# Reversed column streaming for the fp32r projection, FFN and shared-KV/query matmuls

A Trainium2 kernel in raw Bass, reviewed for correctness before it was run.

## The reference

~~~python
import math
import jax, jax.numpy as jnp
from jax import lax
import numpy as np
D_MODEL = 1024
BATCH = 1
SEQ = 1024
DEPTH = 2
CHUNK = 64
N_META = 16
N_A_LAYERS = DEPTH // 2
N_B_LAYERS = DEPTH - N_A_LAYERS
GDN_HEADS = 8
GDN_HEAD_DIM = 128
GDN_WIDTH = GDN_HEADS * GDN_HEAD_DIM
CONV_WIDTH = 4
SB_HEADS = 16
SB_HEAD_DIM = 64
SB_WIDTH = SB_HEADS * SB_HEAD_DIM
SB_BLOCK = 128
D_FF = -(-(8 * D_MODEL) // (3 * 256)) * 256
GDN_IN_COLS = 4 * GDN_WIDTH + 2 * GDN_HEADS
EPS = 1e-6
kernel_name = "yoco_gdn_stickbreaking_hybrid"
def rms_norm(x, g):
    xf = x.astype(jnp.float32)
    y = xf * lax.rsqrt(jnp.mean(xf * xf, axis=-1, keepdims=True) + EPS)
    return (y * g.astype(jnp.float32)).astype(x.dtype)
def l2_normalize(x):
    return x * lax.rsqrt(jnp.sum(x * x, axis=-1, keepdims=True) + EPS)
def causal_depthwise_conv(x, w):
    L = x.shape[1]
    xp = jnp.pad(x, ((0, 0), (CONV_WIDTH - 1, 0), (0, 0)))
    return sum(xp[:, i:i + L] * w[i] for i in range(CONV_WIDTH))
def gated_delta_chunked(q, k, v, g, beta):
    b, nh, L, dk = q.shape
    dv = v.shape[-1]
    n = L // CHUNK
    q = q.reshape(b, nh, n, CHUNK, dk) * (dk ** -0.5)
    k = k.reshape(b, nh, n, CHUNK, dk)
    v = v.reshape(b, nh, n, CHUNK, dv)
    g = g.reshape(b, nh, n, CHUNK)
    beta = beta.reshape(b, nh, n, CHUNK)
    G = jnp.cumsum(g, axis=-1)
    incl = jnp.tril(jnp.ones((CHUNK, CHUNK), dtype=bool))
    strict = jnp.tril(jnp.ones((CHUNK, CHUNK), dtype=bool), -1)
    diff = G[..., :, None] - G[..., None, :]
    decay = jnp.where(incl, jnp.exp(jnp.where(incl, diff, 0.0)), 0.0)
    kk = jnp.einsum('bhnid,bhnjd->bhnij', k, k)
    lower = jnp.eye(CHUNK, dtype=q.dtype) + jnp.where(strict, beta[..., :, None] * decay * kk, 0.0)
    rhs = jnp.concatenate([beta[..., None] * v, (beta * jnp.exp(G))[..., None] * k], axis=-1)
    sol = lax.linalg.triangular_solve(lower, rhs, left_side=True, lower=True, unit_diagonal=True)
    u_base = sol[..., :dv]
    w_corr = sol[..., dv:]
    attn = jnp.einsum('bhnid,bhnjd->bhnij', q, k) * decay
    q_dec = q * jnp.exp(G)[..., None]
    g_last = G[..., -1]
    k_dec = k * jnp.exp(g_last[..., None] - G)[..., None]
    def step(S, inp):
        u_b, w_c, a_c, qd, kd, gl = inp
        u = u_b - jnp.einsum('bhcd,bhde->bhce', w_c, S)
        o = jnp.einsum('bhcd,bhde->bhce', qd, S) + jnp.einsum('bhij,bhje->bhie', a_c, u)
        S = S * jnp.exp(gl)[..., None, None] + jnp.einsum('bhcd,bhce->bhde', kd, u)
        return S, o
    xs = tuple(jnp.moveaxis(t, 2, 0) for t in (u_base, w_corr, attn, q_dec, k_dec, g_last))
    S0 = jnp.zeros((b, nh, dk, dv), dtype=q.dtype)
    _, o = lax.scan(step, S0, xs)
    return jnp.moveaxis(o, 0, 2).reshape(b, nh, L, dv)
def gdn_mixer(h, w_in, conv_w, a_log, dt_bias, onorm_g, w_out):
    b, L, _ = h.shape
    proj = h @ w_in
    qkv = jax.nn.silu(causal_depthwise_conv(proj[..., :3 * GDN_WIDTH], conv_w)).astype(jnp.float32)
    gate = proj[..., 3 * GDN_WIDTH:4 * GDN_WIDTH].astype(jnp.float32)
    a_in = proj[..., 4 * GDN_WIDTH:4 * GDN_WIDTH + GDN_HEADS].astype(jnp.float32)
    b_in = proj[..., 4 * GDN_WIDTH + GDN_HEADS:].astype(jnp.float32)
    heads = lambda t: t.reshape(b, L, GDN_HEADS, GDN_HEAD_DIM).transpose(0, 2, 1, 3)
    q = l2_normalize(heads(qkv[..., :GDN_WIDTH]))
    k = l2_normalize(heads(qkv[..., GDN_WIDTH:2 * GDN_WIDTH]))
    v = heads(qkv[..., 2 * GDN_WIDTH:])
    g = (-jnp.exp(a_log.astype(jnp.float32)) * jax.nn.softplus(a_in + dt_bias.astype(jnp.float32))).transpose(0, 2, 1)
    beta = jax.nn.sigmoid(b_in).transpose(0, 2, 1)
    front = (-N_META) % CHUNK
    back = (-(front + L)) % CHUNK
    p4 = ((0, 0), (0, 0), (front, back), (0, 0))
    p3 = ((0, 0), (0, 0), (front, back))
    o = gated_delta_chunked(jnp.pad(q, p4), jnp.pad(k, p4), jnp.pad(v, p4), jnp.pad(g, p3), jnp.pad(beta, p3))
    o = o[:, :, front:front + L].transpose(0, 2, 1, 3)
    o = o * lax.rsqrt(jnp.mean(o * o, axis=-1, keepdims=True) + EPS) * onorm_g.astype(jnp.float32)
    o = o * jax.nn.silu(gate.reshape(b, L, GDN_HEADS, GDN_HEAD_DIM))
    return o.reshape(b, L, GDN_WIDTH).astype(h.dtype) @ w_out
def shared_kv(h, norm_g, w_kv):
    b, L, _ = h.shape
    kv = (rms_norm(h, norm_g) @ w_kv).astype(jnp.float32).reshape(b, L, 2, SB_HEADS, SB_HEAD_DIM)
    return kv[:, :, 0].transpose(0, 2, 1, 3), kv[:, :, 1].transpose(0, 2, 1, 3)
def sb_mixer(h, k_sh, v_sh, w_q, w_o):
    b, L, _ = h.shape
    q = (h @ w_q).astype(jnp.float32).reshape(b, L, SB_HEADS, SB_HEAD_DIM).transpose(0, 2, 1, 3)
    pad = (-L) % SB_BLOCK
    Lp = L + pad
    p4 = ((0, 0), (0, 0), (0, pad), (0, 0))
    q, k, v = jnp.pad(q, p4), jnp.pad(k_sh, p4), jnp.pad(v_sh, p4)
    nb = Lp // SB_BLOCK
    q_blocks = q.reshape(b, SB_HEADS, nb, SB_BLOCK, SB_HEAD_DIM).transpose(2, 0, 1, 3, 4)
    key_pos = jnp.arange(Lp)
    scale = SB_HEAD_DIM ** -0.5
    def one_block(args):
        q_blk, blk = args
        q_pos = blk * SB_BLOCK + jnp.arange(SB_BLOCK)
        visible = key_pos[None, :] < q_pos[:, None]
        z = jnp.einsum('bhqd,bhkd->bhqk', q_blk, k) * scale
        log_beta = jax.nn.log_sigmoid(z)
        log_keep = jnp.where(visible, log_beta - z, 0.0)
        log_w = log_beta + lax.cumsum(log_keep, axis=3, reverse=True) - log_keep
        w = jnp.where(visible, jnp.exp(log_w), 0.0)
        return jnp.einsum('bhqk,bhkd->bhqd', w, v)
    o = lax.map(one_block, (q_blocks, jnp.arange(nb)))
    o = o.transpose(1, 2, 0, 3, 4).reshape(b, SB_HEADS, Lp, SB_HEAD_DIM)[:, :, :L]
    o = o.transpose(0, 2, 1, 3).reshape(b, L, SB_WIDTH).astype(h.dtype)
    return o @ w_o
def swiglu(h, w_gate_up, w_down):
    gu = h @ w_gate_up
    return (jax.nn.silu(gu[..., :D_FF]) * gu[..., D_FF:]) @ w_down
def setup_inputs(seed: int = 0) -> dict:
    key = jax.random.key(seed)
    ks = jax.random.split(key, 20)
    f32 = jnp.float32
    dense = lambda k, shape, fan_in: jax.random.normal(k, shape, f32) * (fan_in ** -0.5)
    gain = lambda k, shape: 1.0 + 0.02 * jax.random.normal(k, shape, f32)
    dt = jnp.exp(jax.random.uniform(ks[5], (N_A_LAYERS, GDN_HEADS), f32, math.log(1e-3), math.log(1e-1)))
    return {
        "x": jax.random.normal(ks[0], (BATCH, SEQ, D_MODEL), f32),
        "meta_tokens": jax.random.normal(ks[1], (N_META, D_MODEL), f32),
        "gdn_norm_g": gain(ks[2], (N_A_LAYERS, D_MODEL)),
        "gdn_w_in": dense(ks[3], (N_A_LAYERS, D_MODEL, GDN_IN_COLS), D_MODEL),
        "gdn_conv_w": dense(ks[4], (N_A_LAYERS, CONV_WIDTH, 3 * GDN_WIDTH), CONV_WIDTH),
        "gdn_a_log": jnp.log(jax.random.uniform(ks[6], (N_A_LAYERS, GDN_HEADS), f32, 1.0, 16.0)),
        "gdn_dt_bias": dt + jnp.log(-jnp.expm1(-dt)),
        "gdn_onorm_g": gain(ks[7], (N_A_LAYERS, GDN_HEAD_DIM)),
        "gdn_w_out": dense(ks[8], (N_A_LAYERS, GDN_WIDTH, D_MODEL), GDN_WIDTH),
        "kv_norm_g": gain(ks[9], (D_MODEL,)),
        "w_kv": dense(ks[10], (D_MODEL, 2 * SB_WIDTH), D_MODEL),
        "sb_norm_g": gain(ks[11], (N_B_LAYERS, D_MODEL)),
        "sb_w_q": dense(ks[12], (N_B_LAYERS, D_MODEL, SB_WIDTH), D_MODEL),
        "sb_w_o": dense(ks[13], (N_B_LAYERS, SB_WIDTH, D_MODEL), SB_WIDTH),
        "ffn_norm_g": gain(ks[14], (DEPTH, D_MODEL)),
        "ffn_w_gate_up": dense(ks[15], (DEPTH, D_MODEL, 2 * D_FF), D_MODEL),
        "ffn_w_down": dense(ks[16], (DEPTH, D_FF, D_MODEL), D_FF),
        "final_norm_g": gain(ks[17], (D_MODEL,)),
    }
def reference(x, meta_tokens, gdn_norm_g, gdn_w_in, gdn_conv_w, gdn_a_log, gdn_dt_bias,
              gdn_onorm_g, gdn_w_out, kv_norm_g, w_kv, sb_norm_g, sb_w_q, sb_w_o,
              ffn_norm_g, ffn_w_gate_up, ffn_w_down, final_norm_g):
    b = x.shape[0]
    meta = jnp.broadcast_to(meta_tokens.astype(x.dtype)[None], (b, N_META, D_MODEL))
    h = jnp.concatenate([meta, x], axis=1)
    k_sh = None
    v_sh = None
    for layer in range(DEPTH):
        if layer < N_A_LAYERS:
            h = h + gdn_mixer(rms_norm(h, gdn_norm_g[layer]), gdn_w_in[layer], gdn_conv_w[layer],
                              gdn_a_log[layer], gdn_dt_bias[layer], gdn_onorm_g[layer], gdn_w_out[layer])
        else:
            j = layer - N_A_LAYERS
            h = h + sb_mixer(rms_norm(h, sb_norm_g[j]), k_sh, v_sh, sb_w_q[j], sb_w_o[j])
        h = h + swiglu(rms_norm(h, ffn_norm_g[layer]), ffn_w_gate_up[layer], ffn_w_down[layer])
        if layer == N_A_LAYERS - 1:
            k_sh, v_sh = shared_kv(h, kv_norm_g, w_kv)
    return rms_norm(h, final_norm_g)[:, N_META:]
_drawn_inputs = setup_inputs
def setup_inputs(seed=0):
    import zlib
    import numpy as np
    out = dict(_drawn_inputs(seed))
    spreads = {}
    factors = {'gdn_onorm_g': 4.438,
     'kv_norm_g': 5.395,
     'sb_norm_g': 8.0,
     'ffn_norm_g': 3.021,
     'final_norm_g': 2.872}
    for name, (base, spread) in spreads.items():
        noise = np.random.default_rng([zlib.crc32(name.encode()), seed]).standard_normal(out[name].shape)
        drawn = base * np.exp(spread * noise) if base else spread * noise
        out[name] = __import__('jax').numpy.asarray(drawn.astype(out[name].dtype))
    for name, factor in factors.items():
        out[name] = (out[name] * factor).astype(out[name].dtype)
    return out
~~~

## The kernel before

This version passed the check below.

Parts that the change does not touch are left out, as marked.

~~~python
import concourse.bass as bass
from concourse import mybir
from contextlib import ExitStack
F32 = mybir.dt.float32
F32R = mybir.dt.float32r
BF16 = mybir.dt.bfloat16
ALU = mybir.AluOpType
ACT = mybir.ActivationFunctionType
D = 1024
KT = D // 128
SEQ = 1024
META = 16
L = SEQ + META
GH, GD = 8, 128
FF = 2816
EPS = 1e-6
C = 104
NC = L // C
HG = 4
GW = HG * C
LEVELS = 7
BELOW = [(2, 4, 26, 2), (4, 8, 13, 4), (8, 16, 6, 8), (16, 32, 3, 16), (32, 40, 2, 32)]
WIDTH = [52, 52, 48, 48, 64]
TXW = 2 * C + 256
NEG = -1e30
LOG_EXP = "natural_log_exp_and_others"
QB = SEQ // 128
PAIRS = 8
ALL_CH = [(0, 348), (348, 346), (694, 346)]
SEQ_CH = [(META, 512), (META + 512, 512)]
SEQ_NCH = [(META + 256 * i, 256) for i in range(4)]
FG = FF // 256
# ... lines 33 to 42 left out
P_IN = Phase(32, 4, ALL_CH, None)
P_GO = Phase(8, 4, ALL_CH, P_IN)
P_KV = Phase(16, 4, ALL_CH, P_GO)
P_Q = Phase(8, 4, SEQ_CH, P_KV)
P_O = Phase(8, 4, SEQ_CH, P_Q)
TAKEN0 = {P_IN: 6, P_GO: 102, P_KV: 126, P_Q: 174, P_O: 190}
SMALL = 15
OUT_BANK = [4, 6, 0, 2, 4, 6, 0, 2]
# ... lines 51 to 54 left out
CONSTS = 3 + sum(3 if w > 1 << v else 1 for v in range(LEVELS) for _, _, w in level_blocks(1 << v))
UNITS = [(h, i) for big in (7, 6, 5, 4) for h in range(2) for i in (big, 7 - big)]
NU = len(UNITS)
TURNS = [[(0, 1)], [(0, 2)], [(0, 3)], [(0, 3), (3, 1)], [(0, 4), (4, 1)], [(0, 4), (4, 2)], [(0, 4), (4, 3)],
         [(0, 3), (3, 3), (6, 2)]]
V_PARTS = [(0, 4), (4, 4), (8, 1)]
V_SLOT = {9: 0, 10: 1, 11: 2}
# ... lines 62 to 75 left out
TURN_NO = turn_numbers()
# ... lines 77 to 86 left out
X_OF = [0, 4, 1, 2, 5, 3, 6]
GP = 2 * FG
DOWN_K = [(0, 4), (4, 4), (8, 3)]
NP = GP + 4 * len(DOWN_K)
RING = (4, 5)
STEPS = [(p, i) for i in (0, 2, 6, 1, 3, 4, 5) for p in range(2)] + [(p, i) for p in range(2, GP) for i in range(7)]
# ... lines 93 to 95 left out
STEP_NO = {s: n for n, s in enumerate(STEPS)}
RAW_DONE = [max(STEP_NO[p, i] for i in range(7) if i != 5) for p in range(NP)]
REFILL_ORDER = [0, 1, 2, 3, 4, 6, 5]
BLOCKS = [(0, 0), (1, 0), (1, 1), (0, 1)]
KEPT = {0: 0, 1: 1, 6: 2, 3: 3, 2: 4, 5: 5, 4: 6}
# ... lines 101 to 106 left out
ADDS = [(p, i, w, r) for p, i in STEPS for w, r in adds(p, i)]
READ_FROM = [max([e + 1 for e in range(a) if ADDS[e][0] == v[0] and ADDS[e][2] == v[3]], default=0) for a, v in enumerate(ADDS)]
FIRST_ADD = {s: min([a for a, v in enumerate(ADDS) if v[:2] == s], default=None) for s in STEPS}
READ_OUT = [max([a + 1 for a, v in enumerate(ADDS) if STEP_NO[v[:2]] <= n], default=0) for n in range(len(STEPS))]
COMPLETE = {(p, b): max(a + 1 for a, v in enumerate(ADDS) if v[0] == p and v[2] == b) for p in range(NP) for b in BLOCKS}
COMPLETE_STEP = {(p, b): max(STEP_NO[v[:2]] for v in ADDS if v[0] == p and v[2] == b) for p in range(NP) for b in BLOCKS}
GATE_STEP = {k: 8 if k == (0, (0, 0)) else COMPLETE_STEP[k] for k in COMPLETE_STEP if k[0] < GP and k[0] % 2 == 0}
FINISH_AT = {}
# ... lines 115 to 123 left out
SUM_AT = {}
# ... lines 125 to 130 left out
SUM_NO = {s: n for n, s in enumerate([(0, 5), (0, 3), (1, 5), (1, 3), (0, 1), (1, 1), (0, 6), (1, 6)]
                                     + [s for n in sorted(SUM_AT) for s in SUM_AT[n]])}
INTO_NO = {s: n for n, s in enumerate([s for n in sorted(FINISH_AT) for s in FINISH_AT[n] if s[0] >= GP])}
TILE_ORDER = [0, 1, 2, 3, 4, 5, 7, 6]
# ... lines 135 to 148 left out
Y_AT = {len(STEPS) - 5: [0, 1], len(STEPS) - 3: [2, 3], len(STEPS) - 2: [4, 5]}
REFILL_AT = {STEP_NO[GP + 4 * c, 0] + (-3, -1, 1, 2, 4, 5, 7)[o]: (c, i) for c in range(len(DOWN_K)) for o, i in enumerate(REFILL_ORDER)}
def trunk(nc, x, meta_tokens, gdn_norm_g, gdn_w_in, gdn_conv_w, gdn_a_log, gdn_dt_bias, gdn_onorm_g,
# ... lines 152 to 154 left out
    s_in = nc.dram_tensor("s_in", (NC, 128, 32 * C), F32).ap()
    s_kh = nc.dram_tensor("s_kh", (8, 128, L), F32).ap()
    s_kl = nc.dram_tensor("s_kl", (8, 128, L), F32).ap()
    s_dv = nc.dram_tensor("s_dv", (8, 128, L), F32).ap()
    s_g = nc.dram_tensor("s_g", (NC, 8, C), F32).ap()
    s_r = nc.dram_tensor("s_r", (NC, 16, C), F32).ap()
    s_a = [nc.dram_tensor(f"s_a{i}", (FG, 7, 128, n // 2), F32).ap() for i, n in ((0, L), (1, SEQ))]
    s_qh = nc.dram_tensor("s_qh", (8, 128, SEQ), F32).ap()
    s_ql = nc.dram_tensor("s_ql", (8, 128, SEQ), F32).ap()
# ... lines 164 to 173 left out
    with ctx:
        def sem(name):
            return ctx.enter_context(nc.semaphore(name))
        def keep(name, shape, dt=F32):
            return ctx.enter_context(nc.sbuf_tensor(name, shape, dt))
# ... lines 179 to 183 left out
        CONV, GN, ON, KVN, SBN, FN, FIN = 0, 96, 104, 105, 113, 121, 137
        class Mill:
# ... lines 186 to 208 left out
            def parts(self, t):
                return t if self.halves == 1 else t.rearrange("p (s n) -> p s n", s=2)
            def acc(self, n):
                if self.halves == 1:
                    return PS[:, (n + 6) % 8, 0:self.hn]
# ... lines 214 to 232 left out
        for m in mills:
            with ExitStack() as a:
                def ff(name, shape, dt=F32):
                    return a.enter_context(nc.sbuf_tensor(f"{name}_{m.layer}", shape, dt))
                def operand(q):
                    with ExitStack() as b:
                        m.QP[q] = b.enter_context(nc.sbuf_tensor(f"QP{q}_{m.layer}", [128, 4, 2, m.hn], F32R))
                    with ExitStack() as b:
                        m.QF[q] = b.enter_context(nc.sbuf_tensor(f"QF{q}_{m.layer}", [128, 4, 2, m.hn], F32))
                    ff(f"q_space{q}", [128, 8 * m.hn])
                if m.layer:
                    fsq1 = ff("operand_pad", [128, 32])
                    with ExitStack() as b:
                        fo1 = b.enter_context(nc.sbuf_tensor("fo1", [128, QB, D], F32))
# ... lines 247 to 252 left out
                with ExitStack() as b:
                    m.QL3 = b.enter_context(nc.sbuf_tensor(f"QL3_{m.layer}", [128, 4, m.hn], F32R))
# ... lines 255 to 268 left out
                if m.layer:
                    m.sums = [m.sg[:, 0, 1, :], m.sg[:, 1, 1, :]]
                    m.sum_of = m.sums
                    with ExitStack() as b:
                        m.square = b.enter_context(nc.sbuf_tensor("sqt1", [128, m.hn], F32))
# ... lines 274 to 280 left out
        with ExitStack() as a:
            a.enter_context(nc.sbuf_tensor("y_pad", [128, 19168], F32))
            YB = a.enter_context(nc.sbuf_tensor("YB", [128, 2, 2, L], F32R))
            kraw, kWL, kWH = [None] * 4, [None] * 4, [None] * 4
            def kv_slot(s):
                with ExitStack() as b:
                    kraw[s] = b.enter_context(nc.sbuf_tensor(f"kraw{s}", [128, D], F32))
                kWL[s] = a.enter_context(nc.sbuf_tensor(f"kWL{s}", [128, D], F32R))
                kWH[s] = a.enter_context(nc.sbuf_tensor(f"kWH{s}", [128, D], F32R))
            kv_slot(0)
            kv_slot(1)
            a.enter_context(nc.sbuf_tensor("k_pad", [128, 64], F32))
            YA = a.enter_context(nc.sbuf_tensor("YA", [128, 6, 2, L], F32R))
            kv_slot(3)
            kv_slot(2)
        def y_high(t):
            return YB[:, t - 4, 0, :] if t in (4, 5) else YA[:, t if t < 4 else t - 2, 0, :]
        def y_low(t):
            return YB[:, t - 4, 1, :] if t in (4, 5) else YA[:, t if t < 4 else t - 2, 1, :]
        with ExitStack() as a:
            def over_x(name, shape, dt=F32):
                return a.enter_context(nc.sbuf_tensor(name, shape, dt))
            with ExitStack() as b:
                xin = b.enter_context(nc.sbuf_tensor("xin", [128, 9, D], F32))
                prow = b.enter_context(nc.sbuf_tensor("prow", [128, 128], F32))
                prow2 = b.enter_context(nc.sbuf_tensor("prow2", [24, 128], F32))
                sqx = b.enter_context(nc.sbuf_tensor("sqx", [128, D], F32))
            with ExitStack() as b:
                b.enter_context(nc.sbuf_tensor("xpad", [128, KT, L], F32))
                obuf = b.enter_context(nc.sbuf_tensor("obuf", [128, 2, L], F32))
                with ExitStack() as e:
                    cin = e.enter_context(nc.sbuf_tensor("cin", [128, L + 3], F32))
                lastH = b.enter_context(nc.sbuf_tensor("lastH", [128, D], F32R))
                b.enter_context(nc.sbuf_tensor("cin_pad", [128, L + 3 - D], F32))
                cac = b.enter_context(nc.sbuf_tensor("cac", [128, L], F32))
                rsA = b.enter_context(nc.sbuf_tensor("rsA", [128, L], F32))
                with ExitStack() as e:
                    abT = e.enter_context(nc.sbuf_tensor("abT", [128, L], F32))
                lastL = b.enter_context(nc.sbuf_tensor("lastL", [128, D], F32R))
                b.enter_context(nc.sbuf_tensor("abT_pad", [128, L - D], F32))
                alog = b.enter_context(nc.sbuf_tensor("alog", [C, 8], F32))
                dtb = b.enter_context(nc.sbuf_tensor("dtb", [C, 8], F32))
                t80 = [b.enter_context(nc.sbuf_tensor(f"t80_{i}", [C, NC, 8], F32)) for i in range(3)]
                gts = b.enter_context(nc.sbuf_tensor("gts", [C, NC, 8], F32))
                gT = b.enter_context(nc.sbuf_tensor("gT", [8 * NC, C], F32))
            with ExitStack() as b:
                raw45 = [b.enter_context(nc.sbuf_tensor(f"raw{s}", [128, D], F32)) for s in (4, 5)]
# ... lines 328 to 331 left out
            AH = over_x("AH", [128, 2, L], F32R)
            AL = over_x("AL", [128, 2, L], F32R)
            with ExitStack() as b:
                b.enter_context(nc.sbuf_tensor("sqb_pad", [128, 64], F32))
                sqb = b.enter_context(nc.sbuf_tensor("sqb", [128, 2, KT, 348], F32))
        with ExitStack() as a:
            def att_x(name, shape, dt=F32):
                return a.enter_context(nc.sbuf_tensor(name, shape, dt))
# ... lines 340 to 349 left out
        with ExitStack() as a:
            def head_only(name, shape):
                return a.enter_context(nc.sbuf_tensor(name, shape, F32))
            with ExitStack() as b:
                qk2 = b.enter_context(nc.sbuf_tensor("qk2", [128, L], F32))
                sel = b.enter_context(nc.sbuf_tensor("sel", [128, 16, 32], F32))
                selE = b.enter_context(nc.sbuf_tensor("selE", [128, 32], F32))
                rT = b.enter_context(nc.sbuf_tensor("rT", [128, L // 4], F32))
# ... lines 358 to 360 left out
            EG = [head_only(f"EG{g}", [128, GW]) for g in range(2)]
            rB = head_only("rB", [128, 16, C])
            head_only("rpad0", [128, 8, C])
            KQ = [head_only(f"KQ{g}", [128, HG, 2, C]) for g in range(2)]
            onx = head_only("onx", [128, KT, L])
        XH = keep("XH", [128, KT, L], F32R)
        XL = keep("XL", [128, KT, L], F32R)
        with ExitStack() as a:
            rs = a.enter_context(nc.sbuf_tensor("rs", [128, L], F32))
            sqa = a.enter_context(nc.sbuf_tensor("sqa", [128, L], F32))
            sqt = a.enter_context(nc.sbuf_tensor("sqt", [128, 512], F32))
        with ExitStack() as a:
            def gdn_const(name, shape, dt=F32):
                return a.enter_context(nc.sbuf_tensor(name, shape, dt))
# ... lines 375 to 386 left out
        with ExitStack() as a:
            def att(name, shape, dt=F32):
                return a.enter_context(nc.sbuf_tensor(name, shape, dt))
# ... lines 390 to 395 left out
            PB = [att("PB0", [128, 1152]), None]
# ... lines 397 to 410 left out
        with ExitStack() as a:
            def core(name, shape, dt=F32):
                return a.enter_context(nc.sbuf_tensor(name, shape, dt))
# ... lines 414 to 422 left out
            LT = pair("LT", [C, 5 * 256 + 160])
# ... lines 424 to 432 left out
            M = pair("M", [C, GW])
            TX = pair("TX", [128, TXW])
            X5 = pair("X5", [C, 256])
            MB = pair("MB", [C, 256])
            Ru = pair("Ru", [C, 512])
            S = pair("S", [128, 512])
# ... lines 439 to 442 left out
        with ExitStack() as a:
            raw = [a.enter_context(nc.sbuf_tensor(f"raw{s}", [128, D], F32)) for s in range(4)] + raw45
        WL = [keep(f"WL{s}", [128, D], F32R) for s in range(4)] + WL45
        WH = [keep(f"WH{s}", [128, D], F32R) for s in range(4)] + WH45
        raw, WL, WH = raw + kraw, WL + kWL, WH + kWH
        raw, WL, WH = raw + raw[3:4], WL + [lastL], WH + [lastH]
        YH = keep("YH", [128, KT, L], F32R)
        YL = keep("YL", [128, KT, L], F32R)
        PS = ctx.enter_context(nc.psum_tensor("PS", [128, 8, 512], F32))
# ... lines 452 to 472 left out
        SQ_END, R_END = 43, 7
# ... lines 474 to 527 left out
        PARTS = [2] * 8 + [1] * 8 + [2] * 8
# ... lines 529 to 547 left out
        TILES = [(0, META, 8)] + [(META + 128 * t, 128, t) for t in range(8)]
        IN_JOBS = [(h, 2) for h in range(GH)] + [(h, s) for h in range(GH) for s in range(2)] + [(h, 3) for h in range(GH)]
        QKV = 3 * GH
        IN_PLACE = [8 * (1, 0, 2, 3)[s] + h for h, s in IN_JOBS]
        NORMED = range(GH, QKV)
        NORM_JOB = QKV + 1
        LAST = len(IN_JOBS) - 1
        LAST_BANK = [3, 1, 3]
        LAST_SLOT = 10
        GO_ORDER = [(0, 0), (1, 0), (0, 1), (1, 1), (2, 0), (2, 1), (3, 0), (3, 1), (0, 2), (1, 2), (2, 2), (3, 2)] + [(l, ch) for l in range(4, 8) for ch in range(3)]
        GO_BANK = [6, 7, 2, 3, 0, 1, 6, 7, 4, 5] + [i % 6 for i in range(8, 10)] + [i % 6 for i in range(12, 24)]
        GO_PREV = [max([v for v in range(i) if GO_BANK[v] == GO_BANK[i]], default=-1) for i in range(24)]
        PLACE = {P_GO: {lc: i for i, lc in enumerate(GO_ORDER)},
                 P_O: {(l, ch): 2 * l + ch for l in range(8) for ch in range(2)}}
        X_GROUP = [0, 0, 1, 1, 2, 2, 2, 3, 3]
        ON_POOL = (2, 4, 6, 8)
        OPENED = {(0, 0): 1, (1, 0): 2, (0, 1): 3, (1, 1): 4, (0, 2): 5, (1, 2): 6}
        Y_NEED = [(3, 1), (4, 3), (5, 4)]
        @block.sync
        def _(sp):
# ... lines 568 to 638 left out
            def weight(ph, l):
                s = 6 + l % 4 if ph in (P_KV, P_Q) else l % 4
                sp.dma_start(slot3(raw[s]), weights_of(ph, l)).then_inc(raw_in[s], 16)
            def plain(ph, first):
                for l in range(first, ph.jobs):
                    sp.wait_ge(mm_chunk, ph.mm0 + ph.nch * (l - 3))
# ... lines 645 to 711 left out
            def load_pair(j):
                KL, KH, QS = keys_of(j)
# ... lines 714 to 1009 left out
        def _(act):
            def hi(s, count):
                act.wait_ge(raw_in[s], count)
                act.activation(WH[s][:, :], raw[s][:, :], ACT.Copy).then_inc(w_hi, 1)
# ... lines 1014 to 1162 left out
            for c in range(-1, NC + 1):
# ... lines 1164 to 1217 left out
                if c == NC - 1:
                    hi(1, 16 * (P_GO.slot0[1] + 1))
                    high(1, 0)
                if c == 0:
# ... lines 1222 to 1227 left out
            def stream_high(t):
# ... lines 1229 to 1236 left out
                else:
                    act.wait_ge(*since(m.f_mm, len(STEPS)))
                act.activation(y_high(t), hT[:, t, :], ACT.Copy).then_inc(y_hi, 1)
            def mill(m):
                ph = m.before
# ... lines 1242 to 1251 left out
                def first_sum(p):
                    act.wait_ge(*since(m.f_mm, step_done(p, 0)))
                    for w in out_free(m, p, (1, 0)):
                        act.wait_ge(*w)
                    act.activation(m.parts(m.out_block(p, (1, 0))), m.acc(STEP_NO[p, 0]), ACT.Copy).then_inc(m.f_t[0], 1)
                def gated(p, n):
                    act.wait_ge(*since(m.f_s, 4 * (p // 2) + n + 1))
                    act.activation(m.out_block(p, BLOCKS[n]), m.out_block(p, BLOCKS[n]), ACT.Silu).then_inc(m.f_g[0], 1)
                def refill_high(c, i):
                    act.wait_ge(*since(m.x_raw[i], 16 * (c + 1)))
                    kn = DOWN_K[c][1]
                    act.activation(m.q_high(X_OF[i], 0, kn), m.q_full(X_OF[i], 0, kn), ACT.Copy).then_inc(m.d_hi[0], 1)
                def gained(dst, t, h, done):
                    act.activation(dst[:, 0, :], m.half_stream(t, h), ACT.Copy, scale=m.gain_of(t)).then_inc(done[0], 1)
                def square(l, ch):
                    act.wait_ge(taken, m.ready(l, ch))
# ... lines 1268 to 1275 left out
                if m.layer:
                    for s in (2, 3):
                        hi(s, 16 * (ph.slot0[s] + 1))
                for l in range(8):
                    for ch in range(ph.nch):
                        square(l, ch)
                    act.wait_ge(taken, m.ready(l))
                    if l < 4:
                        gained(m.q_high(0, l, 1), l, 0, m.q_a)
                        if 0 < l:
                            hi(l - 1, 16 * (ph.slot0[l - 1] + 2))
                        act.wait_ge(*since(m.q_p, l + 1))
                        act.activation(m.q_full(3, l, 1)[:, 0, :], m.q_full(3, l, 1)[:, 0, :], ACT.Copy, scale=m.gain_of(l)).then_inc(m.q_g[0], 1)
                    else:
                        if l == 4:
                            hi(3, 16 * (ph.slot0[3] + 2))
                        gained(m.q_high(1, l - 4, 1), l, 0, m.q_a)
                        if l == 7:
# ... lines 1294 to 1348 left out
            def high_part(l):
                b, n = l % 2, L if l < 16 else SEQ
                if l // 8 == 1:
                    return
                done = TAKEN0[P_KV] + 3 * (l + 1) if l < 16 else TAKEN0[P_Q] + 2 * (l - 15)
                act.wait_ge(taken, done)
                if l > 1:
                    act.wait_ge(stored[b], stored_by(l - 2))
# ... lines 1357 to 1414 left out
            for unit in range(PAIRS * NU):
# ... lines 1416 to 1445 left out
                elif u in (5, 7):
                    hi(u // 2 - 2, 16 * (P_O.slot0[u // 2 - 2] + 1))
            act.preload_act_table_set(LOG_EXP)
            def result(ch):
# ... lines 1450 to 1466 left out
        def _(dve):
# ... lines 1468 to 1470 left out
            def gain(s, col, count):
                dve.wait_ge(raw_in[s], count)
                dve.tensor_tensor(slot3(raw[s]), slot3(raw[s]), pvec[:, col:col + KT].unsqueeze(2).broadcast_to([128, KT, 128]),
                                  ALU.mult).then_inc(w_gain, 1)
            def low(i):
                t0, n, _ = TILES[i]
                dve.wait_ge(y_hi, i + 1)
                dve.tensor_tensor(YL[:, :, t0:t0 + n], hT[:, :, t0:t0 + n], YH[:, :, t0:t0 + n].bitcast(F32),
                                  ALU.subtract).then_inc(y_lo, 1)
            for i, (t0, n, _) in enumerate(TILES):
# ... lines 1481 to 1490 left out
                if i not in ON_POOL:
                    low(i)
                if i == 3:
                    lo(0, 1)
# ... lines 1495 to 1504 left out
            dve.wait_ge(ab_in, 16)
            dve.tensor_tensor(wab[:, :, 0:16], wab[:, :, 0:16], pvec[:, GN:GN + KT].unsqueeze(2).broadcast_to([128, KT, 16]),
                              ALU.mult).then_inc(ab_h, 1)
            dve.wait_ge(p_cp, 4)
# ... lines 1509 to 1693 left out
            def go_add(l, ch):
# ... lines 1695 to 1697 left out
                dve.tensor_tensor(hT[:, l, t0:t0 + n], PS[:, GO_BANK[i], 0:n], hT[:, l, t0:t0 + n], ALU.add).then_inc(taken, 1)
            def low(ch, g):
                t0, n = ALL_CH[ch]
                dve.wait_ge(x_hi, 2 * ch + g + 1)
                dve.tensor_tensor(XL[:, HG * g:HG * g + HG, t0:t0 + n], onx[:, HG * g:HG * g + HG, t0:t0 + n],
                                  XH[:, HG * g:HG * g + HG, t0:t0 + n].bitcast(F32), ALU.subtract).then_inc(x_lo, 1)
            for c in range(-1, NC + 1):
# ... lines 1705 to 1743 left out
                if c == NC - 1:
                    low(0, 0)
                    low(0, 1)
                if head:
                    scores(h, 1)
# ... lines 1749 to 1779 left out
            gated(NC - 1, 0)
            low(2, 0)
            low(2, 1)
            def stream_low(t):
                dve.wait_ge(y_hi, Y0[P_KV] + TILE_ORDER.index(t) + 1)
                dve.tensor_tensor(y_low(t), hT[:, t, :], y_high(t).bitcast(F32), ALU.subtract).then_inc(y_lo, 1)
            def mill(m):
                ph = m.before
# ... lines 1788 to 1793 left out
                def gained_low(q, k, t, h, high, count):
                    dve.wait_ge(*since(high, count))
                    dve.scalar_tensor_tensor(m.q_low(q, k, 1)[:, 0, :], m.half_stream(t, h), m.gain_of(t),
                                             m.q_high(q, k, 1)[:, 0, :].bitcast(F32), ALU.mult, ALU.subtract).then_inc(m.q_lo[0], 1)
                def gained_less(q, k, t, h, less, done):
                    dve.scalar_tensor_tensor(m.q_full(q, k, 1)[:, 0, :], m.half_stream(t, h), m.gain_of(t),
                                             m.q_full(less, k, 1)[:, 0, :], ALU.mult, ALU.subtract).then_inc(done[0], 1)
                def whole_low(q, high, count):
                    dve.wait_ge(*since(high, count))
                    dve.tensor_tensor(m.q_low(q, 0, 4), m.q_full(q, 0, 4), m.q_high(q, 0, 4).bitcast(F32), ALU.subtract).then_inc(m.q_lo[0], 1)
                def evict(n):
                    p, i = STEPS[n]
                    z = m.acc(n)
                    for j, (w, r) in enumerate(adds(p, i)):
                        a = FIRST_ADD[p, i] + j
# ... lines 1809 to 1841 left out
                def residual(l, ch):
                    t0, n = ph.chunks[ch]
                    place = PLACE[ph][l, ch]
                    dve.wait_ge(mm_chunk, ph.mm0 + place + 1)
                    bank = 2 * (l % 2) + ch if m.layer else GO_BANK[place]
                    dst = hT[:, l, t0:t0 + n]
                    dve.tensor_tensor(dst, PS[:, bank, 0:n], dst, ALU.add).then_inc(taken, 1)
                if m.layer:
                    for s in (2, 3):
# ... lines 1851 to 1923 left out
            def scan(U):
                n = z_place(U)[1]
                dve.wait_ge(t_km, U + 1)
                P = P_of(U)[:, 0:n][:, ::-1]
# ... lines 1928 to 1943 left out
            def project():
# ... lines 1945 to 1954 left out
                for l in range(P_KV.jobs + P_Q.jobs):
# ... lines 1956 to 1963 left out
                    for ch, (t0, n) in enumerate(ph.chunks):
# ... lines 1965 to 1967 left out
                        dve.wait_ge(mm_chunk, ph.mm0 + ph.nch * m + ch + 1)
                        bank = ph.nch * b + ch if ph is P_KV else q_bank(m, ch)
                        dve.tensor_tensor(obuf[:, b, o0:o0 + n], PS[:, bank, 0:n], rs[:, t0:t0 + n],
                                          ALU.mult).then_inc(taken, 1)
                    if l:
# ... lines 1973 to 2007 left out
                dve.tensor_tensor(XL[:, PAIRS - 1, cols], oT[:, 512 * ch:512 * ch + 512], XH[:, PAIRS - 1, cols].bitcast(F32),
                                  ALU.subtract).then_inc(t_ol, 1)
            mill(mills[1])
            for t in range(QB):
                result(t)
        @block.tensor
        def _(pe):
            def chunk(s, bank, t0, n, hi=YH, low=YL, late=None):
                for k in range(KT):
                    if late and k == KT - 1:
                        pe.wait_ge(*late)
                    wh, wl = WH[s][:, 128 * k:128 * k + 128], WL[s][:, 128 * k:128 * k + 128]
                    xh, xl = hi[:, k, t0:t0 + n], low[:, k, t0:t0 + n]
                    pe.matmul(PS[:, bank, 0:n], wl, xh, start=(k == 0), stop=False)
                    pe.matmul(PS[:, bank, 0:n], wh, xl, start=False, stop=False)
                    m = pe.matmul(PS[:, bank, 0:n], wh, xh, start=False, stop=(k == KT - 1))
                m.then_inc(mm_chunk, 1)
            def turn_in(i):
                t0, n, t = TILES[i]
                if i in (0, 2, 4, 7):
                    pe.wait_ge(x_in[X_GROUP[i]], 32 if i == 0 else 16)
                if i >= 2:
                    pe.wait_ge(x_cpa, i - 1)
                    pe.wait_ge(x_cpv, i - 1)
                for half in range(2):
                    for k in range(4):
                        f = 4 * half + k
                        m = pe.transpose(PS[:, 4 + 2 * (i % 2) + half, 128 * k:128 * k + n], xin[0:n, t, 128 * f:128 * f + 128],
# ... lines 2036 to 2093 left out
            def norm_sums(j):
                i, first = IN_PLACE[j], j == NORMED[0]
                if first:
                    pe.wait_ge(q_sel, 6)
                    pe.wait_ge(sml, SMALL)
                pe.wait_ge(q_sq, j - GH + 1)
                for q in range(4):
                    m = pe.matmul(PS[32 * q:32 * q + 32, 7, 0:L // 4], sel[:, i, :], qk2[:, L // 4 * q:L // 4 * q + L // 4],
                                  start=first, stop=False, tile_position=(0, 32 * q))
                m.then_inc(q_sum, 1)
            def norm_eps():
                for c0, c1 in ((0, 128), (128, 256), (256, L // 4)):
                    for q in range(4):
                        m = pe.matmul(PS[32 * q:32 * q + 32, 7, c0:c1], selE[:, :], ones[:, 0:c1 - c0],
                                      start=False, stop=c1 == L // 4, tile_position=(0, 32 * q))
                m.then_inc(q_sum, 1)
            decay_products(0)
# ... lines 2111 to 2247 left out
            def outputs(t, g):
# ... lines 2249 to 2251 left out
                for i in range(HG):
                    y = PS[:, 4 + g, i * C:(i + 1) * C]
                    pe.matmul(y, hd(S[g], i, 128), hd(Qd[t % 2][g], i), start=True, stop=False)
                    m = pe.matmul(y, hd(Ru[g], i, 128), hd(attn[t % 2][g], i), start=False, stop=True)
                m.then_inc(cs["op"][g], 1)
            def to_state(t, g):
# ... lines 2258 to 2386 left out
            def mill(m):
                ph = m.before
                def product(n):
                    p, i = STEPS[n]
                    q, kn, acc, cols = X_OF[i], tiles_of(p), m.acc(n), m.hn // m.halves
                    pe.wait_ge(*since(m.f_lo, n + 1))
                    for w in acc_free(n):
                        pe.wait_ge(*w)
                    if operand_of_step(n):
                        c, i = operand_of_step(n)
                        pe.wait_ge(*since(m.d_lo, 7 * c + REFILL_ORDER.index(i) + 1))
                    for k in range(kn):
                        if p == 0 and i in (0, 2, 6):
                            pe.wait_ge(*since(m.q_lo, {0: 0, 2: 4, 6: 8}[i] + k + 1))
                        elif p == 0 and k == 0:
                            pe.wait_ge(*since(m.q_lo, {1: 13, 3: 14, 4: 15, 5: 16}[i]))
                        wh, wl = m.RH[n % m.ring][:, k, :], m.RL[n % m.ring][:, k, :]
                        xh, xl = m.parts(m.q_high(q, k, 1)[:, 0, :]), m.parts(m.q_low(q, k, 1)[:, 0, :])
                        for w, x, first, last in ((wl, xh, k == 0, False), (wh, xl, False, False), (wh, xh, False, k == kn - 1)):
                            if m.halves == 1:
                                done = pe.matmul(acc, w, x, start=first, stop=last)
                            else:
                                pe.matmul(acc[:, 0, :], w, x[:, 0, :], start=first, stop=last)
                                done = pe.matmul(acc[:, 1, :], w, x[:, 1, :], start=first, stop=last)
                    done.then_inc(m.f_mm[0], 1)
                def drained(n):
                    return since(m.f_d, READ_OUT[n]) if STEPS[n][1] else since(m.f_t, STEPS[n][0] + 1)
                def acc_free(n):
                    taken0 = TAKEN0[ph]
                    if m.layer:
                        return [drained(n - 8)] if n >= 8 else {2: [(taken, taken0 + 16)], 6: [(ssln, R0[ph] + 2)]}.get(n, [])
                    if n < 4:
                        return [(taken, taken0 + (12, 20, 22, 24)[n])]
                    return [drained(n - 2)] if n < 6 else [(ssln, R0[ph] + n - 5)] if n < 8 else [drained(n - 4)]
                def half_total(h):
                    pe.wait_ge(acc_r, ACC0[ph] + ph.nch * 7 - (0 if m.layer == 0 or h else 1))
                    if m.layer:
                        pe.matmul(m.total(h), ones[:, :], m.sum_of[h], start=True, stop=True).then_inc(ss_r, 1)
                    else:
                        pe.wait_ge(*drained(h))
                        for s in range(2):
                            done = pe.matmul(m.total(h)[:, s, :], ones[:, :], m.parts(m.sum_of[h])[:, s, :], start=True, stop=True)
                        done.then_inc(ss_r, 1)
                for n in range(len(STEPS)):
                    product(n)
# ... lines 2432 to 2437 left out
            def scores(U):
                j, u = divmod(U, NU)
                h, i = UNITS[u]
                KL, KH, QS = keys_of(j)
# ... lines 2442 to 2448 left out
                for k, (c0, c1) in enumerate(pieces):
                    z = PSf[:, z0 + c0:z0 + c1]
                    pe.matmul(z, q, KL[h][:, c0:c1], start=True, stop=False)
                    m = pe.matmul(z, q, KH[h][:, c0:c1], start=False, stop=True)
                    if U % 2 == 0 and k == len(pieces) - 2:
                        m.then_inc(t_za, 1)
# ... lines 2455 to 2468 left out
            def turn(U, g):
# ... lines 2470 to 2476 left out
                P = P_of(U)
# ... lines 2478 to 2482 left out
            def weigh(U):
                j, u = divmod(U, NU)
                i = UNITS[u][1]
                V, P, r0 = dV_of(j), (PT_of(U - 2), PT_of(U)), tail_of(U)
                bank, c0 = 6 + i // 4, 128 * (i % 4)
                pe.wait_ge(t_ca, last_turn(U) + 1)
                if u < 4 and j:
                    pe.wait_ge(t_ot, 4 * j - 2 + 2 * (u % 2))
                for k in range(i + 1):
                    for h in range(2):
                        pe.matmul(PS[64 * h:64 * h + 64, bank, c0:c0 + 128], V[:, k, 192 * h:192 * h + 64],
                                  P[h][:, 128 * k:128 * k + 128], start=(k == 0), stop=False, tile_position=(0, 64 * h))
                for h in range(2):
                    m = pe.matmul(PS[64 * h:64 * h + 64, bank, c0 + 96:c0 + 128], V[:, i + 1, 192 * h:192 * h + 64],
                                  P[h][:, r0:r0 + 32], start=False, stop=True, tile_position=(0, 64 * h))
                m.then_inc(t_pv, 1)
            def slot(U):
# ... lines 2500 to 2503 left out
                    scores(U + 3)
                if parts > 1:
                    turn(U, 1)
                if U and (U - 1) % 4 > 1:
                    weigh(U - 1)
                if parts > 2:
                    turn(U, 2)
                if u in V_SLOT and j < PAIRS - 1:
                    turn_values(j + 1, V_SLOT[u])
            def project():
                def tile(s, bank, t0, n, t):
                    wh, wl = WH[s][:, 128 * t:128 * t + 128], WL[s][:, 128 * t:128 * t + 128]
                    xh, xl = y_high(t)[:, t0:t0 + n], y_low(t)[:, t0:t0 + n]
                    pe.matmul(PS[:, bank, 0:n], wl, xh, start=(t == TILE_ORDER[0]), stop=False)
                    pe.matmul(PS[:, bank, 0:n], wh, xl, start=False, stop=False)
                    return pe.matmul(PS[:, bank, 0:n], wh, xh, start=False, stop=(t == TILE_ORDER[-1]))
                def total_kv(ch):
                    n = ALL_CH[ch][1]
                    pe.wait_ge(acc_r, ACC0[P_KV] + 3 * ch + 3)
                    if ch == 2:
                        pe.wait_ge(ssln, R0[P_KV] + 1)
                    pe.matmul(PS[:, 6 + ch % 2, 0:n], ones[:, :], sqb[:, ch % 2, 0, 0:n], start=True, stop=True).then_inc(ss_r, 1)
                for l in range(P_KV.jobs + P_Q.jobs):
                    ph, m = (P_KV, l) if l < P_KV.jobs else (P_Q, l - P_KV.jobs)
                    pe.wait_ge(w_lo, P_KV.job0 + l + 1)
                    if ph is P_Q and m == 1:
                        pe.wait_ge(taken, TAKEN0[P_Q])
                    if ph is P_Q and m == P_Q.jobs - 1:
# ... lines 2532 to 2537 left out
                    if l == 0:
                        for ch, (t0, n) in enumerate(ph.chunks):
                            pe.wait_ge(*since(mills[0].f_d, READ_OUT[len(STEPS) - (2 if ch == 2 else 3)]))
                            for t in TILE_ORDER[0:6]:
                                if ch == 0:
                                    pe.wait_ge(y_lo, Y0[P_KV] + TILE_ORDER.index(t) + 1)
                                tile(6, ch, t0, n, t)
                        for ch, (t0, n) in enumerate(ph.chunks):
                            for t in TILE_ORDER[6:8]:
                                if ch == 0:
                                    pe.wait_ge(y_lo, Y0[P_KV] + TILE_ORDER.index(t) + 1)
                                done = tile(6, ch, t0, n, t)
                            done.then_inc(mm_chunk, 1)
                        continue
                    for ch, (t0, n) in enumerate(ph.chunks):
# ... lines 2553 to 2558 left out
                        if m >= 2:
                            pe.wait_ge(taken, TAKEN0[ph] + ph.nch * (m - 2) + ch + 1)
                        for t in TILE_ORDER:
                            done = tile(6 + l % 4, ph.nch * (m % 2) + ch if ph is P_KV else q_bank(m, ch), t0, n, t)
                        done.then_inc(mm_chunk, 1)
                        if l == 1:
                            total_kv(ch)
            def final(t):
                b, m1, last = OUT_BANK[t], mills[1], len(STEPS) - 1
                if t < 4:
                    for n in (last - 7 + 2 * t, last - 6 + 2 * t):
                        pe.wait_ge(*(since(m1.f_d, READ_OUT[n]) if STEPS[n][1] else since(m1.f_t, STEPS[n][0] + 1)))
                    pe.wait_ge(*since(m1.f_h, max(INTO_NO[p, n] for p in range(NP - 4, NP) for n in (0, 1)) + 1))
                else:
                    pe.wait_ge(*since(m1.f_h, 4 * (NP - GP)))
                    pe.wait_ge(x_cpv, 9 + t - 3)
                for k in range(KT):
                    m = pe.transpose(PS[:, b + k // 4, 128 * (k % 4):128 * (k % 4) + 128],
                                     hT[:, k, META + 128 * t:META + 128 * t + 128], ident[:, :])
# ... lines 2578 to 2595 left out
_INS = ["x", "meta_tokens", "gdn_norm_g", "gdn_w_in", "gdn_conv_w", "gdn_a_log", "gdn_dt_bias", "gdn_onorm_g",
        "gdn_w_out", "kv_norm_g", "w_kv", "sb_norm_g", "sb_w_q", "sb_w_o", "ffn_norm_g", "ffn_w_gate_up",
        "ffn_w_down", "final_norm_g"]
def kernel(**inputs):
# ... lines 2600 to 2602 left out
    from concourse.bass_utils import run_bass_kernel_spmd as _run
    nc = _bacc.Bacc("TRN2", target_bir_lowering=False, num_devices=1)
    arrays, args = {}, []
    for name in _INS:
        a = _np.ascontiguousarray(inputs[name])
        arrays[f"in_{name}"] = a
        args.append(nc.dram_tensor(f"in_{name}", a.shape, _mybir.dt.from_np(a.dtype), kind="ExternalInput").ap())
    out = nc.dram_tensor("out_0", (1, SEQ, D), _mybir.dt.float32, kind="ExternalOutput").ap()
# ... lines 2611 to 2614 left out
~~~

## The change

The three main fp32r matmul helpers (`chunk`, `product` and `tile`) now stream their moving operand from the last column to the first. They write the PSUM accumulator through an equally reversed view. Because both sides are reversed, each output column still lands at its old address, so readers, semaphores and banks stay as they were. Only the order in which TensorE visits the columns should differ.

~~~diff
--- before.py
+++ after.py
@@ -2016,12 +2016,13 @@
                 for k in range(KT):
                     if late and k == KT - 1:
                         pe.wait_ge(*late)
                     wh, wl = WH[s][:, 128 * k:128 * k + 128], WL[s][:, 128 * k:128 * k + 128]
-                    xh, xl = hi[:, k, t0:t0 + n], low[:, k, t0:t0 + n]
-                    pe.matmul(PS[:, bank, 0:n], wl, xh, start=(k == 0), stop=False)
-                    pe.matmul(PS[:, bank, 0:n], wh, xl, start=False, stop=False)
-                    m = pe.matmul(PS[:, bank, 0:n], wh, xh, start=False, stop=(k == KT - 1))
+                    xh, xl = hi[:, k, t0:t0 + n][:, ::-1], low[:, k, t0:t0 + n][:, ::-1]
+                    z = PS[:, bank, 0:n][:, ::-1]
+                    pe.matmul(z, wl, xh, start=(k == 0), stop=False)
+                    pe.matmul(z, wh, xl, start=False, stop=False)
+                    m = pe.matmul(z, wh, xh, start=False, stop=(k == KT - 1))
                 m.then_inc(mm_chunk, 1)
             def turn_in(i):
                 t0, n, t = TILES[i]
                 if i in (0, 2, 4, 7):
@@ -2403,12 +2404,12 @@
                         wh, wl = m.RH[n % m.ring][:, k, :], m.RL[n % m.ring][:, k, :]
                         xh, xl = m.parts(m.q_high(q, k, 1)[:, 0, :]), m.parts(m.q_low(q, k, 1)[:, 0, :])
                         for w, x, first, last in ((wl, xh, k == 0, False), (wh, xl, False, False), (wh, xh, False, k == kn - 1)):
                             if m.halves == 1:
-                                done = pe.matmul(acc, w, x, start=first, stop=last)
+                                done = pe.matmul(acc[:, ::-1], w, x[:, ::-1], start=first, stop=last)
                             else:
-                                pe.matmul(acc[:, 0, :], w, x[:, 0, :], start=first, stop=last)
-                                done = pe.matmul(acc[:, 1, :], w, x[:, 1, :], start=first, stop=last)
+                                pe.matmul(acc[:, 0, :][:, ::-1], w, x[:, 0, :][:, ::-1], start=first, stop=last)
+                                done = pe.matmul(acc[:, 1, :][:, ::-1], w, x[:, 1, :][:, ::-1], start=first, stop=last)
                     done.then_inc(m.f_mm[0], 1)
                 def drained(n):
                     return since(m.f_d, READ_OUT[n]) if STEPS[n][1] else since(m.f_t, STEPS[n][0] + 1)
                 def acc_free(n):
@@ -2512,12 +2513,13 @@
                     turn_values(j + 1, V_SLOT[u])
             def project():
                 def tile(s, bank, t0, n, t):
                     wh, wl = WH[s][:, 128 * t:128 * t + 128], WL[s][:, 128 * t:128 * t + 128]
-                    xh, xl = y_high(t)[:, t0:t0 + n], y_low(t)[:, t0:t0 + n]
-                    pe.matmul(PS[:, bank, 0:n], wl, xh, start=(t == TILE_ORDER[0]), stop=False)
-                    pe.matmul(PS[:, bank, 0:n], wh, xl, start=False, stop=False)
-                    return pe.matmul(PS[:, bank, 0:n], wh, xh, start=False, stop=(t == TILE_ORDER[-1]))
+                    xh, xl = y_high(t)[:, t0:t0 + n][:, ::-1], y_low(t)[:, t0:t0 + n][:, ::-1]
+                    z = PS[:, bank, 0:n][:, ::-1]
+                    pe.matmul(z, wl, xh, start=(t == TILE_ORDER[0]), stop=False)
+                    pe.matmul(z, wh, xl, start=False, stop=False)
+                    return pe.matmul(z, wh, xh, start=False, stop=(t == TILE_ORDER[-1]))
                 def total_kv(ch):
                     n = ALL_CH[ch][1]
                     pe.wait_ge(acc_r, ACC0[P_KV] + 3 * ch + 3)
                     if ch == 2:
~~~

## The check

The check is the build for the chip, then a run in the instruction-level simulator with its race detector on. The run must end, and the outputs must be finite and agree with the reference within bounds. The ways it can end:

A. it passes
B. a data race: two accesses to the same memory (SBUF, PSUM or DRAM) that nothing orders, a PSUM bank conflict among them
C. a semaphore race: a wait that different increments can meet, or an increment or clear that is not ordered with a wait and can change what the wait sees
D. deadlock or hang: instructions wait on each other for ever, whether the build finds the cycle, the simulator stops, or the run times out
E. NaN or inf turns up in an output or on the way
F. wrong values: finite, but they differ from the reference by more than the check allows
G. a read of memory that was never written or still holds another tile's data, or an access out of bounds
H. the build refuses the kernel: no space, an operand or instruction that the hardware rules do not allow, or a check of the builder such as low-precision accumulation
I. the chip stops the program with an error

## The review, before the run

**Layout.** In `chunk`, element j of the view is column n-1-j in `xh`, in `xl` and in `z = PS[:, bank, 0:n][:, ::-1]`. Column c of the product still lands at `PS[:, bank, c]`. `tile` does the same. In `product` each half is reversed within itself (`acc[:, 0, :][:, ::-1]` with `x[:, 0, :][:, ::-1]`), so the halves are not exchanged. Readers such as `go_add`, `residual`, `evict` and the `obuf` scaling keep forward views and see the same columns. A one-sided reversal would give wrong values, but every pair is matched.

**Weights.** `wh` and `wl` are not reversed, so the contraction and the output partitions are unchanged.

**Accumulation.** All three matmuls of a k step use the same reversed output. `start` is still on the first matmul and `stop` on the last. The zero region is the bank and the quadrants written. The span stays in the same bank: the start is element n-1 and the walk ends at element 0. The sum per element runs in the same order, so the numerics should be bit-identical.

**Semaphores.** `chunk` still gives one `mm_chunk` increment per call. `product` gives one `f_mm` increment on the last matmul, which is still the second half when `halves == 2`. `tile` returns its last matmul for `done.then_inc(mm_chunk, 1)`. No wait moved, so counts over jobs, chunks and `STEPS` are unchanged.

**Races and reuse.** The byte sets read and written are the same per instruction. The waits on `taken`, `drained(n)`, `q_lo`, `d_lo`, `w_lo` and `y_lo` cover the same bytes. The `late` wait in `chunk` still precedes the k = 7 reads. No bank has a new owner.

**Uninitialised or out-of-bounds reads.** A reversed slice of `0:n` covers 0..n-1 exactly, for n = 348, 346, 512 or 260. There is no off-by-one at either end.

**Operand legality.** This is the only thing that really changes. The kernel already uses a reversed view in `P = P_of(U)[:, 0:n][:, ::-1]`, but that is a VectorE scan. It shows that the slicing syntax and the encoding of a negative step work there. It says nothing about an fp32r matmul with a step of -1 on the moving side and on the PSUM destination. No PE instruction shown in the old code does this.

The shapes hint that fp32r matmuls carry a pair rule. `ALL_CH = [(0, 348), (348, 346), (694, 346)]` splits 1040 into even lengths, where 347/347/346 would be the natural thirds. `SEQ_CH`, `SEQ_NCH` and the 260-column halves are even too, and every visible start offset is even. If the hardware handles fp32r columns in pairs, an instruction check would plausibly also require unit step and an aligned pair at the destination.

The reversed view has a step of -1, and its destination does not start on an 8-byte boundary. For n = 348 the destination starts at element 347, byte offset 1388, which is 4 mod 8. For n = 346, 512 and 260 the first element is 345, 511 and 259, again 4 mod 8. Before the change, the `chunk` and `tile` destinations began at byte 0 of their bank.

The Trainium skill's PSUM page gives 8-byte cachelines and says non-contiguous patterns slow matmuls. That is a speed statement and does not forbid a step of -1. Its SBUF page on operand start alignment asks only for element alignment, which 4 mod 8 satisfies. So the general rules allow the pattern, and only an fp32r-specific rule would refuse it. The even chunking is indirect evidence for such a rule.

**Least trusted place.** The reversed destination in the fp32r matmuls, first met in `chunk` with `z = PS[:, bank, 0:n][:, ::-1]`. If the build accepts it, nothing downstream differs and the check should pass.

A 0.41, B 0.02, C 0.01, D 0.01, E 0.01, F 0.04, G 0.01, H 0.47, I 0.02

Forecast: H

## The result

The version passed the check. It also gave the right result on a Trainium2 chip.

## Which parts matter

Each of these was run through the same check:

- the change without its part at lines 2020 to 2023 (from `xh, xl = hi[:, k, t0:t0 + n], low[:, k, t0:t0 + n]`) of the kernel before: passed the check
- the change without its part at lines 2407 to 2410 (from `done = pe.matmul(acc, w, x, start=first, stop=last)`) of the kernel before: passed the check
- the change without its part at lines 2516 to 2519 (from `xh, xl = y_high(t)[:, t0:t0 + n], y_low(t)[:, t0:t0 + n]`) of the kernel before: passed the check

## Why

The change reverses an iteration order and leaves the mapping from column to address alone.

In `chunk`, element j of `hi[:, k, t0:t0 + n][:, ::-1]`, of the matching `low` view and of `z = PS[:, bank, 0:n][:, ::-1]` is column n-1-j in all three. The product of column c therefore still goes to PSUM column c. `tile` is built the same way. The weights `wh` and `wl` are unchanged.

**Accumulation.** All three matmuls of a k step use the same reversed output, so each address receives the same terms in the same order as before. `start` remains on the first matmul and `stop` on the last. The span is 0 to n-1, at most 512 fp32, so its first written element (at most 511, byte 2044) lies in the bank that the forward view used, and the zero region is unchanged. A slice such as `[:, n-1:0:-1]` would have dropped column 0 (not run). Reversing `z` for only one of the three matmuls would have added column c to column n-1-c and given finite wrong values (not run).

**Two halves.** Layer 0 has 1040 / 2 = 520 columns, which exceeds one bank of 512, so `product` splits them into 2 × 260. The code reverses inside a half, `acc[:, 0, :][:, ::-1]` against `x[:, 0, :][:, ::-1]`, so half 0 stays half 0. Reversing the half axis on `acc` alone would have exchanged columns c and c + 260 (not run). One matmul's output stays in one bank and 520 columns do not fit one, so the two halves lie in different banks and the second half's `start` does not clear the first half's bits. The exact bank layout is in the part of `acc` left out above.

**Readers.** `evict` (`z = m.acc(n)`), `first_sum`, `go_add`, `residual` and the `obuf` scaling read forward views of the same addresses, and they need no change.

**Ordering.** Each helper still increments on its last matmul: `m.then_inc(mm_chunk, 1)`, `done.then_inc(m.f_mm[0], 1)`, and the matmul that `tile` returns. Increments per job and per step are unchanged, and no wait moved. Each matmul reads and writes the same set of bytes, so `drained(n)`, `taken`, `q_lo`, `d_lo`, `w_lo` and `y_lo` guard what they guarded before. Had `tile` returned an earlier matmul, readers could have been released before the last product; the code returns the last one.

**Operand rules.** This was the real question. The build accepted a step of -1 on the fp32r moving operand and on the PSUM destination, with a start 4 bytes past an 8-byte boundary (element 347 at n = 348). The simulator and a chip run gave right results.

**Runs with a part left out.** With any one of the three helpers put back to forward order, the kernel still passed. So none of the three is needed for the other two to pass, and forward and reversed helpers can be mixed in this way; runs with two of them put back are not shown. That agrees with the fact that only addresses, not order, pass between a helper and its readers.

**Not settled.** No run reversed only one side, used an odd column count, or used a step other than ±1 in these helpers. The reason for the even chunk lengths in `ALL_CH` is not shown. No timing is shown, so the effect on speed is open.

## On a chip

A chip run is reported and gave the right result, so a legality or layout difference between simulator and chip is closed for these shapes. What remains open is speed: the Trainium skill's PSUM page warns that non-contiguous PSUM patterns slow matmuls, but it does not say whether a step of -1 counts, and no timing is shown.

## The review in hindsight

The forecast was H and the version passed. The layout, accumulation, semaphore and reuse sections were right, and they already carried the argument for A.

The step that went wrong is "If the hardware handles fp32r columns in pairs, an instruction check would plausibly also require unit step and an aligned pair at the destination." It began from even numbers in `ALL_CH`, guessed a pair rule from them, then added a second guess, unit step and 8-byte alignment, on top. Even chunk lengths constrain at most a count, and reversal keeps the count: n is still 348, 346, 512 or 260. No printed line of the code ties them to direction or start parity.

The review itself noted that "the general rules allow the pattern, and only an fp32r-specific rule would refuse it", yet gave the unseen rule more weight than the stated one. Text available beforehand pointed the other way. The Trainium skill's tensor-engine page gives a range of column steps that includes negative ones, from -1,023 to 1,024, for the weight operand under fast weight load, and its PSUM page describes matmul outputs with a strided pattern as working. Neither covers fp32r, but both make a ban on stepped TensorE patterns less likely. The existing reversed view in the scan also showed that the builder forms a negative step.

## What to carry to other kernels

When a matmul's moving operand and its PSUM output are reversed, check that both carry the same reversal in every matmul of the accumulation group, and that a split axis is reversed inside each part and not across parts. Check too that the reversed span stays inside its bank, that readers still use the forward addresses, and that each increment stays on the last matmul; here these held, and any one of the three helpers could be put back to forward order with the check still passing. Here a step of -1 on fp32r moving and PSUM operands was accepted by the build and right on a trn2 chip, for the even column counts used. Do not turn a regularity in shapes into an operand rule without a line that states it.
